# A change to a kernel

A Trainium2 kernel in raw Bass. Each change is traced through the code before it is run; then its result is given, and at the end why.

## The inputs

From the reference program:

~~~python
D_MODEL = 1024
BATCH = 1
SEQ = 256
DEPTH = 2
CHUNK = 64
N_MIXERS = 2
HEAD_SIZE = 64
N_HEADS = D_MODEL // HEAD_SIZE
D_FF = 4 * D_MODEL
CONV_WIDTH = 3
D_DECAY_LORA = 64
D_AAA_LORA = 64
D_MV_LORA = 32
D_GATE_LORA = 160
N_CONV_LAYERS = (DEPTH + 1) // 2
N_RWKV_LAYERS = DEPTH // 2
N_VRES = max(N_RWKV_LAYERS - 1, 0)
N_MOD = 6
NORM_EPS = 1e-6
GN_EPS = 64e-5
Q_BLOCK = 128
HEAD_DIM = 64
A_HEADS = D_MODEL // HEAD_DIM
A_KV_HEADS = 4
IDX_HEADS = 8
IDX_DIM = 64
TOPK_MAX = 256
B_HEADS = D_MODEL // HEAD_DIM
D_FF_2 = 4 * D_MODEL
ROPE_THETA = 10000.0
EPS = 1e-6
N_A = DEPTH // 2
N_B = DEPTH - N_A
A_Q = A_HEADS * HEAD_DIM
A_KV = A_KV_HEADS * HEAD_DIM
A_QI = IDX_HEADS * IDX_DIM
A_IN = A_Q + 2 * A_KV + A_QI + IDX_DIM + IDX_HEADS
A_SPLITS = [A_Q, A_Q + A_KV, A_Q + 2 * A_KV, A_Q + 2 * A_KV + A_QI, A_Q + 2 * A_KV + A_QI + IDX_DIM]
B_QK = B_HEADS * HEAD_DIM
B_KV_IN = 2 * B_QK + B_HEADS
_drawn_inputs = setup_inputs
def setup_inputs(seed=0):
    out = dict(first_inputs(seed))
    for name, value in second_inputs(seed + 1).items():
        if name != "x":
            out[name + "_2"] = value
    return out
def setup_inputs(seed=0):
    import zlib
    import numpy as np
    out = dict(_drawn_inputs(seed))
    spreads = {}
    factors = {'rw_w1': 6.603,
     'rw_w2': 5.769,
     'rw_a0': 2.797,
     'rw_a1': 3.127,
     'rw_a2': 2.884,
     'rw_ln_w': 2.964,
     'rw_ln_b': 4.306,
     'g_kv_2': 29.45,
     'g_attn_b_2': 28.976,
     'g_mlp_2': 4.816,
     'g_final_2': 30.468}
    for name, (base, spread) in spreads.items():
        noise = np.random.default_rng([zlib.crc32(name.encode()), seed]).standard_normal(out[name].shape)
        drawn = base * np.exp(spread * noise) if base else spread * noise
        out[name] = __import__('jax').numpy.asarray(drawn.astype(out[name].dtype))
    for name, factor in factors.items():
        out[name] = (out[name] * factor).astype(out[name].dtype)
    return out
~~~

## The kernel

This version passes the check below. Parts that the changes do not touch are left out, as marked.

~~~python
from contextlib import ExitStack
import concourse.bass as bass
import numpy as np
from concourse import mybir
ALU = mybir.AluOpType
ACT = mybir.ActivationFunctionType
F32 = mybir.dt.float32
F32R = mybir.dt.float32r
AX_X = mybir.AxisListType.X
P = 128
SEQ = 256
D = 1024
KT = D // P
# ... lines 14 to 16 left out
HD = 64
# ... lines 18 to 26 left out
RD, RA, RG = 64, 64, 160
# ... lines 28 to 32 left out
VEC_ADA_B, VEC_NORM_G, VEC_CONV_W, VEC_MU = 0, 96, 128, 152
VEC_W0, VEC_A0, VEC_KK, VEC_KA, VEC_RK, VEC_LNW, VEC_LNB = 200, 208, 216, 224, 232, 240, 248
VEC_C, VEC_FINAL, VEC_GA, VEC_GKV, VEC_GB, VEC_GMLP, VEC_GFIN = 256, 264, 272, 280, 288, 296, 312
N_VEC = 320
# ... lines 37 to 41 left out
CONST_COLS, CONST_AT = {}, [0]
# ... lines 43 to 49 left out
def constant_table():
    t = np.zeros((P, N_CONST), np.float32)
    def put(name, a):
        lo, hi = CONST_COLS[name]
# ... lines 54 to 82 left out
def build(nc, A, out):
    with ExitStack() as ctx:
        sems = {}
        def sem(name):
            if name not in sems:
                sems[name] = ctx.enter_context(nc.semaphore(name))
            return sems[name]
# ... lines 90 to 95 left out
        def at(name, shape, off, dt=F32):
            return nc.alloc_sbuf_tensor_at(name, shape, dt, offset=off)
        def new(name, shape, dt=F32):
            return at(name, shape, here(4 * int(np.prod(shape[1:]))), dt)
        FM = [P, KT, SEQ]
        FMB = 4 * KT * SEQ
# ... lines 102 to 109 left out
        tmp = new("tmp", FM)
        sq = new("sq", FM)
        r_off = [here(FMB) for _ in range(6)]
# ... lines 113 to 117 left out
        vecT = new("vecT", [P, N_VEC])
# ... lines 119 to 123 left out
        def c_(name):
            lo, hi = CONST_COLS[name]
            i = max(i for i in range(3) if CONST_AT[i] <= lo)
            return const[i][:, lo - CONST_AT[i]:hi - CONST_AT[i]]
# ... lines 128 to 132 left out
        QUERY = (slice(0, P), slice(P, PACK))
        x_in = at("x_in", [P, QT, D], scr_off)
        vec_in = at("vec_in", [P, 3, P], scr_off + 8192)
        ada_off = act_off + [tmp_off] + r_off[0:5]
        ada_buf = [at(f"ada_buf{i}", [P, 2, D], o) for i, o in enumerate(ada_off)]
        ada_row = [at(f"ada_row{i}", [P, 2 * P], r_off[5] + 1024 * i) for i in range(2)]
# ... lines 139 to 144 left out
        zf = [at(f"zf{i}", [P, 2, SEQ], scr_off + 12 * 1024 + 2048 * i) for i in range(2)]
        relu_b = [at(f"relu{i}", [P, 2, SEQ], scr_off + 16 * 1024 + 2048 * i) for i in range(2)]
        RW = [at(f"rw{i}", FM, r_off[i]) for i in range(6)]
        rw_r, rw_k, rw_v, rw_c, rw_a, rw_kk = RW
        lora1 = at("lora1", [P, KT, RD + RA + RG], scr_off)
        lora_w2 = at("lora_w2", [P, D], scr_off + 9216)
        lora_a2 = lora_w2
# ... lines 152 to 158 stand in the diff
        def pair_new(name, shape, dt=F32):
            off = act_off[0] + next_at[0]
            next_at[0] += 4 * int(np.prod(shape[1:]))
            assert next_at[0] <= 4 * FMB
            return at(name, shape, off)
        def scratch_new(name, shape):
            off = scr_off + next_at[1]
# ... lines 166 to 178 left out
        y_wkv, g_wkv = tmp, sq
        q_fm = at("q_fm", FM, r_off[0])
        kA_fm = at("kA_fm", [P, 2, SEQ], r_off[1])
        k_dup = at("k_dup", [P, KV_HEADS, SEQ], r_off[1] + 2048)
        qi_fm = at("qi_fm", [P, 4, SEQ], r_off[2])
        ki_fm = at("ki_fm", [P, 1, SEQ], r_off[2] + 4096)
        vA_tok = at("vA_tok", [P, QT, 256], r_off[2] + 5120)
# ... lines 186 to 210 left out
        acc = [ctx.enter_context(nc.psum_tensor(f"acc{i}", [P, 2, SEQ], F32)) for i in range(4)]
        un = [ctx.enter_context(nc.psum_tensor(f"un{i}", [P, 2, SEQ], F32)) for i in range(2)]
        stat_ps = ctx.enter_context(nc.psum_tensor("stat_ps", [P, 2, SEQ], F32))
        misc = ctx.enter_context(nc.psum_tensor("misc", [P, 2, SEQ], F32))
# ... lines 215 to 230 left out
        def cols(w, c0, n=UC, r0=0):
# ... lines 232 to 278 left out
        W_HALF = (slice(0, KT // 2), slice(KT // 2, KT))
# ... lines 280 to 282 left out
        V_MLP = [17]
        V_RKV = V_MLP[0] + 16
# ... lines 285 to 294 left out
        N_CONV, N_MLP0, N_RW, N_MLP1, N_FIN1, N_A, N_MLP2, N_B, N_MLP3, N_OUT = range(10)
# ... lines 296 to 300 left out
        const_in, const_b_in, x_loaded, vec_loaded, lora_loaded, bf_loaded = (sem(n) for n in ("const_in", "const_b_in", "x_loaded", "vec_loaded", "lora_loaded", "bf_loaded"))
        landed = [sem(f"unit_landed{i}") for i in range(NSTAGE)]
        hi_made, lo_made, unit_done, un_free = (sem(n) for n in ("hi_made", "lo_made", "unit_done", "un_free"))
        VEC_DMAS = 2
        def freed(v):
            return v + 1 if v < V_X else v - 3
        ADA_SETS = 12
        ADA_PIECES = 4
        N_ADA = ADA_SETS * ADA_PIECES
# ... lines 310 to 356 left out
        ada_used, ada_copied, ada_turned, ada_added = (sem(n) for n in ("ada_used", "ada_copied", "ada_turned", "ada_added"))
        const_mid_in = sem("const_mid_in")
        @block.sync
        def _(sp):
            sp.dma_start(vec_in[:, 0:2, :], A["vec_table"][0:2 * P].rearrange("(t r) q -> r t q", r=P)).then_inc(vec_loaded, 16)
            sp.dma_start(vec_in[0:N_VEC - 2 * P, 2, :], A["vec_table"][2 * P:]).then_inc(vec_loaded, 16)
            sp.dma_start(const[0][:], A["const_table"][:, CONST_AT[0]:CONST_AT[1]]).then_inc(const_in, 16)
            sp.dma_start(x_in[:], A["x"][0].rearrange("(a p) d -> p a d", p=P)).then_inc(x_loaded, 16)
            def load_unit(u):
                if u >= NSTAGE:
                    sp.wait_ge(lo_made, 2 * (u - NSTAGE + 1))
                for lo, hi, src in units[u]:
                    sp.dma_start(stage[u % NSTAGE][:, :, lo:hi], src).then_inc(landed[u % NSTAGE], 32 // len(units[u]))
            def load_piece(k):
                if k >= ADA_ONCE + ADA_RING:
                    sp.wait_ge(ada_used, k - ADA_RING + 1)
                sp.dma_start(ada_buf[ada_slot(k)][:], ada_src(k)).then_inc(ada_landed[ada_slot(k) - ADA_ONCE], 16)
            for k in range(ADA_FIRST):
                if k == ADA_FIRST - 1:
                    load_unit(0)
                sp.dma_start(ada_buf[ada_slot(k)][:], ada_src(k)).then_inc(ada_first_landed[k], 16)
# ... lines 378 to 388 stand in the diff
                    sp.dma_start(lora_g2b[:, :], A["rw_g2"][0, P:RG, :]).then_inc(lora_loaded, 16)
                if u == U_MLP[1] + UPD:
                    sp.wait_ge(sem("x_ready"), 8 * N_MLP1 + 8)
                    sp.dma_start(const[2][:], A["const_table"][:, CONST_AT[2]:]).then_inc(const_b_in, 16)
                if u == U_F:
                    sp.wait_ge(sem("x_ready"), 8 * N_MLP2 + 8)
                    sp.dma_start(b_f[:], A["b_f_2"].rearrange("(h a) -> h a", a=1)).then_inc(bf_loaded, 16)
# ... lines 396 to 399 left out
                elif u > NSTAGE and u + 8 < N_ADA:
                    load_piece(u + 8)
            out_v = out[0].rearrange("(a p) d -> p a d", p=P)
            sp.wait_ge(un_free, freed(V_OUT + 3))
            sp.dma_start(out_v, out_tok[:]).then_inc(sem("stored"), 16)
            sp.wait_ge(sem("stored"), 16)
        tp_done, x_ready = sem("tp_done"), sem("x_ready")
# ... lines 407 to 413 stand in the diff
        cum_ready, exp_ready, built = (sem(n) for n in ("cum_ready", "exp_ready", "built"))
        g_done, tok_done, tok_out, inv_ready, lak_ready, v_built, end_ready = (
            sem(n) for n in ("g_done", "tok_done", "tok_out", "inv_ready", "lak_ready", "v_built", "end_ready"))
        x1_done, x1_out, nm_ready, t1_done, t1_out, dx_done = (sem(n) for n in ("x1_done", "x1_out", "nm_ready", "t1_done", "t1_out", "dx_done"))
        rhs_done, rhs_out, u_done, u_out, y_done, y_out, s_done, state_ready = (
            sem(n) for n in ("rhs_done", "rhs_out", "u_done", "u_out", "y_done", "y_out", "s_done", "state_ready"))
        rk_ready, gn_mean_done, yc_ready, ycsq_ready, gn_var_done, gv_root, bonus_done, bonus_ready, bonus_shifted, bonus_gated, weighed, scaled, group_done, last_done = (
# ... lines 421 to 429 left out
        @block.gpsimd
        def _(pool):
            G = nc.gpsimd
            chain = sem("pool_chain")
            count = [0]
            def link(ins):
# ... lines 436 to 450 stand in the diff
            pool.wait_ge(sem("bd_zeroed"), 1)
            pool.wait_ge(sem("rw_ready"), 1)
            pool.wait_ge(un_free, freed(V_RKV + 7))
            wc = w_cum[:].rearrange("p (c s) -> p c s", c=CHUNKS)
            wi = w_inv[:].rearrange("p (c s) -> p c s", c=CHUNKS)
            def in_chunks(m, p, lo, hi):
                return m[lo:hi, p, :].rearrange("p (c s) -> p c s", c=CHUNKS)
            def build_bk(p):
# ... lines 459 to 463 left out
                for h, (lo, hi) in enumerate(((0, HD), (HD, P))):
                    o = CHUNK * h
                    G.tensor_tensor(b_bd[lo:hi, :, o:o + CHUNK], in_chunks(rw_a, p, lo, hi), wi[lo:hi], ALU.mult)
                    link(G.tensor_tensor(k_bd[lo:hi, :, o:o + CHUNK], in_chunks(rw_k, p, lo, hi), wi[lo:hi], ALU.mult))
            def build_ar(p):
# ... lines 469 to 473 left out
                for h, (lo, hi) in enumerate(((0, HD), (HD, P))):
                    o = CHUNK * h
                    nkk = in_chunks(rw_kk, p, lo, hi)
                    G.tensor_copy(m[lo:hi, :, o:o + 1], nkk[:, :, 0:1])
                    link(G.tensor_tensor(m[lo:hi, :, o + 1:o + CHUNK], nkk[:, :, 1:CHUNK], wc[lo:hi, :, 0:CHUNK - 1], ALU.mult))
                G.tensor_tensor(m[:, :, P:P + CHUNK], in_chunks(rw_r, p, 0, P), wc, ALU.mult).then_inc(sem("built"), 1)
            def gate_products(p):
                spread = lambda vec: vecT[:, vec + p:vec + p + 1].to_broadcast([P, SEQ])
                link(G.tensor_tensor(rw_c[:, p, :], rw_r[:, p, :], rw_k[:, p, :], ALU.mult))
                G.tensor_tensor(rw_c[:, p, :], rw_c[:, p, :], spread(VEC_RK), ALU.mult).then_inc(rk_ready, 1)
                if p == 0:
                    pool.wait_ge(lora2_out, 20)
                G.tensor_tensor(rw_k[:, p, :], g_wkv[:, p, :], spread(VEC_LNW), ALU.mult).then_inc(sem("gate_weighed"), 1)
# ... lines 487 to 503 left out
            for step, j in GROUP_POOL:
                if step == "weigh":
                    pool.wait_ge(yc_ready, j + 1)
                    t = slice(*GN_GROUPS[j])
                    G.tensor_tensor(rw_k[:, t, :], y_wkv[:, t, :], rw_k[:, t, :], ALU.mult).then_inc(weighed, 1)
                elif step == "gate":
                    pool.wait_ge(bonus_shifted, j + 1)
                    t = slice(2 * j, 2 * j + 2)
                    G.tensor_tensor(rw_v[:, t, :], rw_v[:, t, :], g_wkv[:, t, :], ALU.mult).then_inc(bonus_gated, 1)
                else:
# ... lines 514 to 516 left out
                    G.tensor_tensor(rw_k[:, t, :], rw_k[:, t, :], rw_v[:, t, :], ALU.add).then_inc(group_done, 1)
            def odd_lows(n):
                for k in range(1, KT, 2):
                    pool.wait_ge(h_hi_made, H_BASE[n] + k + 1)
                    G.tensor_tensor(h_lo[:, k, :], tmp[:, k, :], h_hi[:, k, :].bitcast(F32), ALU.subtract).then_inc(h_odd_made, 1)
            odd_lows(N_A)
            pool.wait_ge(const_b_in, 16)
            for r in range(N_ROPE):
# ... lines 525 to 527 left out
                else:
                    pool.wait_ge(un_free, freed(V_A + ROPE_USE[r]))
# ... lines 530 to 545 left out
        def _(act):
            A_ = nc.scalar.activation
            def split_half(u, s):
# ... lines 549 to 555 left out
                half = W_HALF[s]
# ... lines 557 to 562 left out
            def link(ins):
                count[0] += 1
                ins.then_inc(chain, 1)
                act.wait_ge(chain, count[0])
            def load_tables(set_id):
                act.add_instruction(mybir.InstLoadActFuncSet(name=nc.get_next_instruction_name(), engine=mybir.EngineType.Activation,
                                                             ins=[], outs=[], act_func_set_id=set_id))
            def square(n, t):
# ... lines 571 to 573 left out
                A_(sq[:, t, :], x[:, t, :], ACT.Square).then_inc(sq_ready, 1)
# ... lines 575 to 586 left out
            def norm_root(n):
                act.wait_ge(stat_done, n + 1)
                A_(rstd[:, 1, :], stat_ps[:, 0, :], ACT.Ln, bias=eps_norm).then_inc(log_done, 1)
                act.wait_ge(log_done, n + 1)
                A_(rstd[:, 2, :], rstd[:, 1, :], ACT.Exp, scale=-0.5).then_inc(root_ready, 1)
            def norm_split(base, hi, shift):
                for t in range(KT):
                    act.wait_ge(normed, base + t + 1)
                    if shift is None:
                        A_(hi[:, t, :], tmp[:, t, :], ACT.Copy).then_inc(h_hi_made, 1)
                    else:
                        A_(hi[:, t, :], tmp[:, t, :], ACT.Identity, bias=shift[:, t:t + 1]).then_inc(h_hi_made, 1)
            def z_split(zc, j):
                act.wait_ge(zf_ready, zf_count(zc))
                A_(z_hi[:, 2 * j:2 * j + 2, :], zf[zc % 2][:], ACT.Copy).then_inc(z_hi_made, 1)
            def evac(u, v, dst, scale=1.0):
                act.wait_ge(unit_done, u + 1)
                A_(dst, un[v % 2][:], ACT.Copy, scale=scale).then_inc(un_free, 1)
# ... lines 605 to 627 left out
            def copy_set(s):
                if s is None:
                    return
                act.wait_ge(ada_used, ADA_PIECES * (s + 1))
                if s >= 2:
                    act.wait_ge(ada_turned, s - 1)
                A_(ada_row[s % 2][:], ada_sums(s)[:, s % 2, :], ACT.Copy).then_inc(ada_copied, 1)
            load_tables(6)
            act.wait_ge(un_free, freed(V_VEC))
            A_(small[:, 8:16], vecT[:, VEC_C:VEC_C + KT], ACT.Exp, scale=-1.0).then_inc(silu_e, 1)
# ... lines 638 to 643 left out
            for j in range(12):
                if j < 8:
                    dst = (b_gate if j < 4 else tmp)[:, 2 * (j % 4):2 * (j % 4) + 2, :]
# ... lines 647 to 651 left out
            last_splits(U_CONV_OUT, N_MLP0)
            copy_set(ada_set_copied_at(S_OUT + UPD - 1))
            norm_split(H_BASE[N_MLP0], h_hi, mods[0][:, 24:32])
            mlp(0, N_RW)
            mix_dst = (h_hi, z_hi, h_hi)
            def mix_split(m):
                act.wait_ge(mix_ready, m + 1)
                A_(mix_dst[m // KT][:, m % KT, :], mixf[:, m % 4, :], ACT.Copy).then_inc(mix_hi, 1)
            for t in range(KT + 2):
                if t < KT:
                    act.wait_ge(hs_normed, t + 1)
                    A_(tmp[:, t, :], tmp[:, t, :], ACT.Identity, bias=mods[1][:, t:t + 1]).then_inc(hs_shifted, 1)
# ... lines 664 to 666 left out
                mix_split(m)
            def wkv_build(p):
                if p:
                    act.wait_ge(built, p)
                A_(w_cum[:], rw_c[:, p, :], ACT.Exp, scale=-DECAY).then_inc(exp_ready, 1)
                A_(w_inv[:], rw_c[:, p, :], ACT.Exp, scale=DECAY).then_inc(exp_ready, 1)
                if p:
                    act.wait_ge(tok_done, 3 * p - 2)
                else:
                    act.wait_ge(sem("bd_zeroed"), 1)
                v = rw_v[:, p, :].rearrange("p (c s) -> p c s", c=CHUNKS)
# ... lines 678 to 699 stand in the diff
                split(U_RWK + j + 2)
# ... lines 701 to 714 stand in the diff
                if j == 6:
                    load_tables(6)
                    for k in range(4):
                        s2 = slice(2 * k, 2 * k + 2)
                        act.wait_ge(ss_ready, k + 1)
# ... lines 720 to 734 stand in the diff
                    t = slice(*GN_GROUPS[j])
                    act.wait_ge(yc_ready, j + 1)
                    A_(rw_kk[:, t, :], y_wkv[:, t, :], ACT.Square).then_inc(ycsq_ready, 1)
                elif step == "root":
                    t = slice(*GN_GROUPS[j])
                    act.wait_ge(gn_var_done, j + 1)
                    link(A_(rw_kk[:, t, :], gn_bank[j][:, 0:GN_GROUPS[j][1] - GN_GROUPS[j][0], :], ACT.Ln, bias=eps_group))
                    link(A_(rw_kk[:, t, :], rw_kk[:, t, :], ACT.Exp, scale=-0.5))
                    A_(rw_r[:, t, :], rw_kk[:, t, :], ACT.Square).then_inc(gv_root, 1)
                else:
                    act.wait_ge(bonus_ready, j + 1)
                    for t in (2 * j, 2 * j + 1):
                        ins = A_(rw_v[:, t, :], rw_v[:, t, :], ACT.Identity, bias=vecT[:, VEC_LNB + t:VEC_LNB + t + 1])
                    ins.then_inc(bonus_shifted, 1)
            for slot in range(PAIRS + 1):
                for n, (step, p, j, h) in enumerate(wkv_steps(slot)):
                    half = slice(2 * h, 2 * h + 2)
                    if step == "tok":
                        for m, (dst, src) in ((0, (v_tok, un[0])), (1, (b_tok, un[1]))) if h == 0 else ((2, (k_tok, un[0])),):
                            act.wait_ge(tok_done, 3 * p + m + 1)
                            A_(dst[p % 2][:], bank4(src), ACT.Copy).then_inc(tok_out, 1)
                    elif step == "x1":
                        act.wait_ge(x1_done, 2 * p + h + 1)
                        A_(inv_x[:, half, :], bank4(acc[h])[:, 0:2, :], ACT.Copy).then_inc(x1_out, 1)
                        if h == 1 and p + 1 < PAIRS:
                            wkv_build(p + 1)
                    elif step == "t1":
                        act.wait_ge(t1_done, 10 * p + 2 * (j - 1) + h + 1)
                        A_(t1[:, half, :], bank4(acc[h])[:, 0:2, :], ACT.Copy).then_inc(t1_out, 1)
                    elif step == "rhs":
                        act.wait_ge(rhs_done, CHUNKS * p + j + 1)
                        A_(wkv_rhs[:], stat_ps[:, 0, 0:P], ACT.Copy).then_inc(rhs_out, 1)
                    elif step == "u":
                        act.wait_ge(u_done, CHUNKS * p + j + 1)
                        A_(wkv_u[:], stat_ps[:, 0, 0:P], ACT.Copy).then_inc(u_out, 1)
                    for group in GROUP_ACT.get(n, ()) if slot == PAIRS else ():
                        group_step(*group)
            def rw_split(j):
# ... lines 773 to 775 left out
                A_(z_hi[:, 2 * j:2 * j + 2, :], rw_k[:, 2 * j:2 * j + 2, :], ACT.Copy).then_inc(z_hi_made, 1)
# ... lines 777 to 786 left out
            def attention(kind, z0):
                b = HEADS * kind
                for i in range(HEADS + 6):
# ... lines 790 to 796 left out
                    if 1 <= i <= HEADS:
                        k = i - 1
                        act.wait_ge(sum_ready, b + k + 1)
                        A_(probs[k % NA][:, QUERY[0]], probs[k % NA][:, QUERY[0]], ACT.Copy, scale=stat[k % NA][:, 4:5]).then_inc(p0_ready, 1)
                    if 2 <= i < HEADS + 2:
# ... lines 802 to 805 left out
                        A_(probs_t[k % 2][:], flat((stat_ps, misc)[k % 2])[:, 0:3 * P]
                           .rearrange("p (c q) -> p c q", c=3), ACT.Copy).then_inc(pt_out, 1)
# ... lines 808 to 811 left out
            def rope_load(u, v, r, n, scale=1.0, signal=None):
# ... lines 813 to 815 left out
                A_(rope_in[r % 2][:, 0:n, :], un[v % 2][:, 0:n, :], ACT.Copy, scale=scale).then_inc(signal or un_free, 1)
            rope_load(U_KI, V_A, ROPE_KI, 1, signal=ki_loaded)
            split(U_KI + 2)
            act.wait_ge(un_free, freed(V_A))
# ... lines 820 to 824 left out
            def score_relus(qt):
                act.wait_ge(score_done, qt + 1)
                for n in range(IDX_HEADS // 2):
# ... lines 828 to 830 left out
                    A_(score_r[n % 2][:, :, 0:KEYS[qt]], acc[n][:, :, 0:KEYS[qt]], ACT.Relu).then_inc(score_relu, 1)
# ... lines 832 to 872 left out
        def _(dve):
# ... lines 874 to 876 left out
            def link(ins):
                count[0] += 1
                ins.then_inc(chain, 1)
                dve.wait_ge(chain, count[0])
            def split_half(u, s):
# ... lines 882 to 885 left out
                half = W_HALF[s]
# ... lines 887 to 985 left out
            def add_set(s):
# ... lines 987 to 991 left out
                c0 = 8 * (s % 6)
# ... lines 993 to 1008 left out
            for j in range(12):
                if j < 8:
                    split(U_CONV_IN + j + 2)
                else:
# ... lines 1013 to 1015 left out
                    dve.wait_ge(un_free, freed(V_CONV + 7))
                    V.tensor_tensor(u_pad[:, t0:t0 + 2, 2:PADT], un[(V_CONV + j) % 2][:], tmp[:, t0:t0 + 2, :], ALU.mult).then_inc(un_free, 1)
                    dve.wait_ge(un_free, freed(V_CONV + j))
# ... lines 1019 to 1045 left out
            def mix_in(m):
                if m >= 4:
                    dve.wait_ge(mix_lo, m - 3)
                mix(mixf[:, m % 4, :], m % KT, mix_mu[m // KT]).then_inc(mix_ready, 1)
            def mix_low(m):
                hi, lo = mix_dst[m // KT]
                if m == KT:
                    dve.wait_ge(mix_lo, KT)
                dve.wait_ge(mix_hi, m + 1)
                V.tensor_tensor(lo[:, m % KT, :], mixf[:, m % 4, :], hi[:, m % KT, :].bitcast(F32), ALU.subtract).then_inc(mix_lo, 1)
            for t in range(KT + 1):
                if t < KT:
                    norm_mul(tmp, t, gain[:, 2, :]).then_inc(hs_normed, 1)
                if 1 <= t <= KT:
# ... lines 1060 to 1062 left out
                    V.tensor_scalar(sq[:, k, 0:1], tmp[:, k, 0:1], -1.0, None, ALU.mult).then_inc(xx_ready, 1)
                    dve.wait_ge(xx_ready, k + 1)
                    mix_in(k)
            def mixes(m0, m1):
                for m in range(m0, m1 + 2):
                    if m < m1:
                        mix_in(m)
                    if m - 2 >= m0:
# ... lines 1071 to 1073 left out
            for j in range(12):
# ... lines 1075 to 1078 left out
                if j == 4:
                    dve.wait_ge(un_free, freed(V_RKV + 3))
                    dve.wait_ge(mix_lo, 3 * KT)
                    for k in range(4):
                        for t in (2 * k, 2 * k + 1):
                            ins = V.tensor_scalar(rw_kk[:, t, :], rw_k[:, t, :], vecT[:, VEC_KK + t:VEC_KK + t + 1], None, ALU.mult)
                        ins.then_inc(kk0_ready, 1)
                if j == 6:
                    for k in range(4):
                        dve.wait_ge(ss_done, k + 1)
                        V.tensor_scalar(tmp[:, 2 * k:2 * k + 2, :], acc[k][:], 1e-24, None, ALU.max).then_inc(ss_ready, 1)
                if j == 7:
                    dve.wait_ge(ss_ready, 4)
                    dve.wait_ge(ss_root, 4)
                    link(V.tensor_tensor(tmp[:], tmp[:], sq[:], ALU.mult))
                    link(V.tensor_tensor(tmp[:], tmp[:], sq[:], ALU.mult))
# ... lines 1095 to 1106 stand in the diff
                    V.scalar_tensor_tensor(out=rw_k[:], in0=tmp[:], scalar=1.0, in1=rw_k[:], op0=ALU.add, op1=ALU.mult)
                    V.scalar_tensor_tensor(out=rw_a[:], in0=rw_a[:], scalar=-1.0, in1=rw_kk[:], op0=ALU.mult, op1=ALU.mult).then_inc(sem("rw_ready"), 1)
            dve.wait_ge(unit_done, U_RWV + 4)
            dve.wait_ge(end_ready, 1)
            bc4 = lambda m, n: m.unsqueeze(1).to_broadcast([P, n, m.shape[-1]])
            def group_step(step, j):
                if step == "bonus":
                    t = slice(2 * j, 2 * j + 2)
                    dve.wait_ge(bonus_done, j + 1)
                    V.tensor_tensor(rw_v[:, t, :], bonus_bank[j][:], rw_v[:, t, :], ALU.mult).then_inc(bonus_ready, 1)
                    return
                t, bank = slice(*GN_GROUPS[j]), gn_bank[j][:, 0:GN_GROUPS[j][1] - GN_GROUPS[j][0], :]
# ... lines 1119 to 1121 left out
                else:
                    dve.wait_ge(gv_root, j + 1)
                    s, r = rw_a[:, t, :], rw_kk[:, t, :]
                    link(V.scalar_tensor_tensor(out=s, in0=bank, scalar=GN_EPS, in1=rw_r[:, t, :], op0=ALU.add, op1=ALU.mult))
                    link(V.scalar_tensor_tensor(out=s, in0=s, scalar=-3.0, in1=r, op0=ALU.add, op1=ALU.mult))
                    dve.wait_ge(weighed, j + 1)
                    V.scalar_tensor_tensor(out=rw_k[:, t, :], in0=rw_k[:, t, :], scalar=-0.5, in1=s, op0=ALU.mult, op1=ALU.mult).then_inc(scaled, 1)
            for slot in range(PAIRS + 1):
                for n, (step, p, j, h) in enumerate(wkv_steps(slot)):
                    half, half2 = slice(2 * h, 2 * h + 2), slice(2 * P * h, 2 * P * (h + 1))
                    xt = inv_t[p % 2]
                    if step == "gram":
# ... lines 1134 to 1136 left out
                        V.tensor_tensor(n_t[:, half, :], raw_n, bc4(c_("before"), 2), ALU.mult)
                        V.tensor_tensor(n_m[0][:, half, :], raw_n, bc4(level_t[:, 1, :], 2), ALU.mult)
                        link(V.tensor_tensor(lrb_t[p % 2][:, half, :], acc[h][:, :, P:P + CHUNK], bc4(c_("upto"), 2), ALU.mult))
                        V.tensor_tensor(xt[:, half, :], xt[:, half, :], bc4(ident, 2), ALU.add).then_inc(inv_ready, 1)
                    elif step == "tok":
                        raw_k = acc[2 + h]
                        V.tensor_tensor(lak_t[p % 2][:, half, :], raw_k[:, :, 0:P], bc4(c_("before"), 2), ALU.mult)
                        V.tensor_tensor(lrk_t[p % 2][:, half, :], raw_k[:, :, P:P + CHUNK], bc4(c_("upto"), 2), ALU.mult).then_inc(lak_ready, 1)
# ... lines 1145 to 1179 left out
            V.tensor_tensor(rw_k[:, KT - 1, :], rw_k[:, KT - 1, :], rw_v[:, KT - 1, :], ALU.add).then_inc(last_done, 1)
# ... lines 1181 to 1188 left out
            for t in range(KT):
                norm_mul(x, t, vecT[:, VEC_FINAL:VEC_FINAL + KT]).then_inc(x_ready, 1)
            def rope(r, n, dst):
# ... lines 1192 to 1194 left out
                V.tensor_tensor(dst, dst, rope_c[:, 0:n, :], ALU.add).then_inc(rope_done, 1)
# ... lines 1196 to 1231 left out
            def scores(qt):
                dst = score[:, QUERY[qt]]
# ... lines 1234 to 1315 left out
        def _(pe):
            MM = nc.tensor.matmul
# ... lines 1318 to 1368 left out
            def h_ready(base):
                def ready(kt):
                    if kt % 2 and base in H_ODD_ON_POOL:
                        pe.wait_ge(h_odd_made, KT // 2 * H_ODD_ON_POOL.index(base) + kt // 2 + 1)
                    else:
                        pe.wait_ge(h_lo_made, base + kt + 1)
                return ready
            def z_ready(zc):
                return lambda kt: pe.wait_ge(z_lo_made, zc + kt // 2 + 1) if kt % 2 == 0 else None
            def ada_products(k):
# ... lines 1379 to 1391 left out
                ins.then_inc(ada_used, 1)
# ... lines 1393 to 1430 left out
            for j in range(4):
                if j == 1:
                    pe.wait_ge(un_free, freed(V_VEC))
                if j >= 2:
                    pe.wait_ge(x_ready, 2 * (j - 1))
# ... lines 1436 to 1441 left out
                ada_products(k)
            turn_set(0)
            turn_set(1)
            for j in range(12):
                free_bank(V_CONV + j)
                unit(U_CONV_IN + j, un[(V_CONV + j) % 2], (h_hi, h_lo), h_ready(H_BASE[N_CONV]) if j == 0 else None)
# ... lines 1448 to 1486 stand in the diff
                        for m in range(2):
                            ins = MM(acc[k][:, m, :], head_ones, tmp[:, 2 * k + m, :], start=True, stop=True)
                        ins.then_inc(ss_done, 1)
# ... lines 1490 to 1496 stand in the diff
                            ins.then_inc(lora2_done, 1)
            pe.wait_ge(lora2_out, 20)
            pe.wait_ge(un_free, freed(V_RKV + 11))
            def group_step(step, j):
                if step == "bonus":
                    pe.wait_ge(inv_ready, 12 * PAIRS)
# ... lines 1503 to 1505 left out
                    for m in range(2):
                        ins = MM(bonus_bank[j][:, m, :], head_ones, rw_c[:, 2 * j + m, :], start=True, stop=True)
# ... lines 1508 to 1513 left out
                for m, t in enumerate(range(*GN_GROUPS[j])):
                    ins = MM(gn_bank[j][:, m, :], head_mean, (y_wkv if step == "mean" else rw_kk)[:, t, :], start=True, stop=True)
                ins.then_inc(gn_mean_done if step == "mean" else gn_var_done, 1)
            for slot in range(PAIRS + 1):
                for n, (step, p, j, h) in enumerate(wkv_steps(slot)):
                    half = (2 * h, 2 * h + 1)
# ... lines 1520 to 1561 left out
                    else:
                        c, i, q = j, CHUNKS * p + j, p % 2
                        before = state[(c - 1) % 2]
                        if step == "rhs":
                            out_ = stat_ps[:, 0, 0:P]
# ... lines 1567 to 1569 left out
                            MM(out_, lak_t[q][:, c, :], v_tok[q][:, c, :], start=(c == 0), stop=True).then_inc(rhs_done, 1)
                        elif step == "u":
                            pe.wait_ge(rhs_out, i + 1)
                            pe.wait_ge(inv_ready, 12 * p + 11 + h)
                            MM(stat_ps[:, 0, 0:P], xt[:, c, :], wkv_rhs[:], start=True, stop=True).then_inc(u_done, 1)
                        else:
                            pe.wait_ge(u_out, i + 1)
                            if c < CHUNKS - 1:
                                MM(stat_ps[:, 0, 0:P], b_tok[q][:, c, :], wkv_u[:], start=True, stop=False)
                                MM(stat_ps[:, 0, 0:P], k_tok[q][:, c, :], v_tok[q][:, c, :], start=False, stop=True).then_inc(s_done, 1)
# ... lines 1580 to 1585 left out
                            MM(y, v_tok[q][:, c, :], lrk_t[q][:, c, :], start=False, stop=True).then_inc(y_done, 1)
# ... lines 1587 to 1599 left out
            def attention(kind, k_of, v_of):
                b = HEADS * kind
                for i in range(-3, HEADS + 1):
                    k = i + 3
                    if k < HEADS:
                        lo = HD * (k % 2)
# ... lines 1606 to 1612 left out
                    if 0 <= i < HEADS:
# ... lines 1614 to 1617 left out
                        dst = flat((stat_ps, misc)[i % 2])
# ... lines 1619 to 1621 left out
                    if i >= 1:
                        h = i - 1
                        lo = HD * (h % 2)
# ... lines 1625 to 1651 left out
            def index_scores(qt):
# ... lines 1653 to 1656 left out
                for h in range(IDX_HEADS):
                    lo = HD * (h % 2)
# ... lines 1659 to 1740 left out
~~~

## The check

Each version is built for the chip and then run in the instruction-level simulator with its race detector on. The run must end, and the outputs must be finite and agree with the reference within bounds. A version can fail by a data race, a semaphore race, a deadlock, NaN or inf, wrong values, a read of memory that it has not written, or a refusal by the build. The simulator fills memory that was never written with NaN and refuses most reads of bytes that still belong to an earlier tile. The race detector takes semaphore waits and drains, with what follows from them, as order. Queue order serves between TensorE's matmuls and transposes, except in the row-tile case below; on another engine it does not order a compute instruction's write after an earlier compute instruction's read, whatever the distance. It also counts as data races, when nothing orders them, two engines on one PSUM bank and 32-partition quadrant, reads included; two matmuls from different row tiles of one tiling mode into one bank and quadrant; and two Pool instructions in which different Q7 cores both read or both write the same 16 partitions, the cores being counted from each operand's start partition. A wait on an engine's compute instruction covers its earlier compute instructions. Most reads of SBUF or PSUM bytes last written under another tensor's name are refused, padding included.

## Change 1, to the kernel above

~~~diff
--- before.py
+++ after.py
@@ -152,7 +152,8 @@
         lora_g2a = at("lora_g2a", [P, D], scr_off + 14336)
         lora_g2b = at("lora_g2b", [32, D], scr_off + 18432)
         lora_h = at("lora_h", [P, 4, SEQ], scr_off + 22528)
-        lora_in_w, lora_in_a, lora_in_g = rw_c, rw_a, rw_v
+        lora1_mu = at("lora1_mu", [P, KT, RD + RA + RG], r_off[3])
+        LORA_COLS = ((0, RD, 1), (RD, RD + RA, 4), (RD + RA, RD + RA + RG, 5))
         mixf = at("mixf", [P, 4, SEQ], r_off[5])
         BD = [P, CHUNKS, P]
         next_at = [0, 0]
@@ -378,11 +379,11 @@
             for u in range(1, NU):
                 if u == U_MLP[0] + 8:
                     sp.dma_start(const[1][:], A["const_table"][:, CONST_AT[1]:CONST_AT[2]]).then_inc(sem("const_mid_in"), 16)
+                    sp.wait_ge(sem("x_ready"), 8 * N_MLP0 + 8)
+                    for (lo, hi, _), name in zip(LORA_COLS, ("rw_w1", "rw_a1", "rw_g1")):
+                        sp.dma_start(lora1[:, :, lo:hi], A[name][0].rearrange("(t p) n -> p t n", p=P)).then_inc(sem("lora1_loaded"), 16)
                 if u == U_RWK + NSTAGE:
                     sp.wait_ge(sem("x_ready"), 8 * N_RW + 8)
-                    sp.dma_start(lora1[:, :, 0:RD], A["rw_w1"][0].rearrange("(t p) n -> p t n", p=P)).then_inc(lora_loaded, 16)
-                    sp.dma_start(lora1[:, :, RD:RD + RA], A["rw_a1"][0].rearrange("(t p) n -> p t n", p=P)).then_inc(lora_loaded, 16)
-                    sp.dma_start(lora1[:, :, RD + RA:], A["rw_g1"][0].rearrange("(t p) n -> p t n", p=P)).then_inc(lora_loaded, 16)
                     sp.dma_start(lora_w2[0:RD, :], A["rw_w2"][0]).then_inc(lora_loaded, 16)
                     sp.dma_start(lora_w2[RD:RD + RA, :], A["rw_a2"][0]).then_inc(lora_loaded, 16)
                     sp.dma_start(lora_g2a[:, :], A["rw_g2"][0, 0:P, :]).then_inc(lora_loaded, 16)
@@ -407,7 +408,7 @@
         sq_ready, stat_done, log_done, ms_ready, root_ready = (sem(n) for n in ("sq_ready", "stat_done", "log_done", "ms_ready", "root_ready"))
         normed, h_hi_made, h_lo_made, h_odd_made = (sem(n) for n in ("normed", "h_hi_made", "h_lo_made", "h_odd_made"))
         zf_ready, z_hi_made, z_lo_made, relu_ready = (sem(n) for n in ("zf_ready", "z_hi_made", "z_lo_made", "relu_ready"))
-        lora_mixed, lora1_done, lora1_out, lora2_done, lora2_out = (sem(n) for n in ("lora_mixed", "lora1_done", "lora1_out", "lora2_done", "lora2_out"))
+        lora1_scaled, lora1_done, lora1_out, lora2_done, lora2_out = (sem(n) for n in ("lora1_scaled", "lora1_done", "lora1_out", "lora2_done", "lora2_out"))
         hs_normed, hs_shifted, xx_ready, mix_ready, mix_hi, mix_lo = (
             sem(n) for n in ("hs_normed", "hs_shifted", "xx_ready", "mix_ready", "mix_hi", "mix_lo"))
         kk0_ready, kksq_ready, ss_done, ss_ready, ss_root = (sem(n) for n in ("kk0_ready", "kksq_ready", "ss_done", "ss_ready", "ss_root"))
@@ -436,15 +437,15 @@
                 count[0] += 1
                 ins.then_inc(chain, 1)
                 pool.wait_ge(chain, count[0])
+            pool.wait_ge(sem("lora1_loaded"), 16 * 3)
+            pool.wait_ge(ada_used, N_ADA)
+            for lo, hi, which in LORA_COLS:
+                mu = vecT[:, VEC_MU + 8 * which:VEC_MU + 8 * which + 8].unsqueeze(2).to_broadcast([P, KT, hi - lo])
+                G.tensor_tensor(lora1_mu[:, :, lo:hi], lora1[:, :, lo:hi], mu, ALU.mult).then_inc(lora1_scaled, 1)
             for m in range(KT):
                 pool.wait_ge(mix_hi, m + 1)
                 G.tensor_tensor(h_lo[:, m, :], mixf[:, m % 4, :], h_hi[:, m, :].bitcast(F32), ALU.subtract).then_inc(mix_lo, 1)
-            pool.wait_ge(sem("xx_ready"), KT)
-            for dst, which in ((lora_in_w, 1), (lora_in_a, 4), (lora_in_g, 5)):
-                mu = vecT[:, VEC_MU + 8 * which:VEC_MU + 8 * which + 8].unsqueeze(2).to_broadcast([P, KT, SEQ])
-                link(G.tensor_tensor(dst[:], sq[:], mu, ALU.mult))
-                G.tensor_tensor(dst[:], dst[:], tmp[:], ALU.add).then_inc(sem("lora_mixed"), 1)
-            pool.wait_ge(sem("lora2_done"), 8)
+            pool.wait_ge(sem("lora2_done"), 4)
             for m in (b_bd, k_bd, v_bd, ar[0], ar[1]):
                 ins = G.memset(m[:], 0.0)
             ins.then_inc(sem("bd_zeroed"), 1)
@@ -678,22 +679,21 @@
                 A_(v_bd[0:HD, :, 0:CHUNK], v[0:HD], ACT.Copy)
                 A_(v_bd[HD:P, :, CHUNK:P], v[HD:P], ACT.Copy).then_inc(v_built, 1)
             def lora1_outs(n):
-                if n == 0:
-                    load_tables(2)
                 act.wait_ge(lora1_done, n + 1)
                 if n == 0:
                     A_(lora_h[0:RD, 0, :], acc[0][0:RD, 0, :], ACT.Tanh).then_inc(lora1_out, 1)
                 elif n == 1:
-                    A_(lora_h[RD:RD + RA, 1, :], acc[1][RD:RD + RA, 0, :], ACT.Copy).then_inc(lora1_out, 1)
+                    A_(lora_h[RD:RD + RA, 1, :], acc[0][RD:RD + RA, 0, :], ACT.Copy).then_inc(lora1_out, 1)
                 else:
-                    A_(lora_h[:, 2, :], acc[2][:, 0, :], ACT.Sigmoid).then_inc(lora1_out, 1)
-                    A_(lora_h[0:RG - P, 3, :], acc[3][0:RG - P, 0, :], ACT.Sigmoid).then_inc(lora1_out, 1)
-            def lora2_outs(which):
-                dst, vec = ((rw_a, VEC_A0), (rw_c, VEC_W0))[which]
-                for t in range(KT):
-                    if t % 2 == 0:
-                        act.wait_ge(lora2_done, 4 * which + t // 2 + 1)
-                    A_(dst[:, t, :], acc[t // 2][:, t % 2, :], ACT.Sigmoid, bias=vecT[:, vec + t:vec + t + 1]).then_inc(lora2_out, 1)
+                    A_(lora_h[:, 2, :], acc[1][:, 0, :], ACT.Sigmoid).then_inc(lora1_out, 1)
+                    A_(lora_h[0:RG - P, 3, :], acc[2][0:RG - P, 0, :], ACT.Sigmoid).then_inc(lora1_out, 1)
+            def lora2_outs(half):
+                for n in range(4):
+                    t = 4 * half + n
+                    if n % 2 == 0:
+                        act.wait_ge(lora2_done, 2 * half + n // 2 + 1)
+                    A_(rw_a[:, t, :], acc[n // 2][:, n % 2, :], ACT.Sigmoid, bias=vecT[:, VEC_A0 + t:VEC_A0 + t + 1]).then_inc(lora2_out, 1)
+                    A_(rw_c[:, t, :], acc[2 + n // 2][:, n % 2, :], ACT.Sigmoid, bias=vecT[:, VEC_W0 + t:VEC_W0 + t + 1]).then_inc(lora2_out, 1)
             for j in range(12):
                 dst = (rw_k, rw_r, rw_v)[j // 4]
                 evac(U_RWK + j, V_RKV + j, dst[:, 2 * (j % 4):2 * (j % 4) + 2, :])
@@ -701,14 +701,13 @@
                 if j == 3:
                     for m in range(2 * KT, 3 * KT):
                         mix_split(m)
-                if 3 <= j <= 5:
-                    lora1_outs(j - 3)
-                if j == 7:
+                if j == 0:
                     load_tables(2)
-                if 7 <= j <= 8:
-                    lora2_outs(j - 7)
+                    for n in range(3):
+                        lora1_outs(n)
+                if 1 <= j <= 2:
+                    lora2_outs(j - 1)
                 if j == 5:
-                    act.wait_ge(lora_mixed, 3)
                     for k in range(4):
                         act.wait_ge(kk0_ready, k + 1)
                         A_(tmp[:, 2 * k:2 * k + 2, :], rw_kk[:, 2 * k:2 * k + 2, :], ACT.Square).then_inc(kksq_ready, 1)
@@ -720,15 +719,14 @@
                         link(A_(sq[:, s2, :], tmp[:, s2, :], ACT.Ln))
                         A_(sq[:, s2, :], sq[:, s2, :], ACT.Exp, scale=-0.5).then_inc(ss_root, 1)
                 if j == 9:
-                    load_tables(6)
                     act.wait_ge(cum_ready, 1)
-                    act.wait_ge(lora2_done, 12)
+                    act.wait_ge(lora2_done, 8)
                     A_(w_end[:], rw_c[:].rearrange("p t (c s) -> p t c s", c=CHUNKS)[:, :, :, CHUNK - 1], ACT.Exp, scale=-DECAY).then_inc(end_ready, 1)
                     wkv_build(0)
                 if j == 10:
                     act.wait_ge(sem("rw_ready"), 1)
                     for k in range(4):
-                        act.wait_ge(lora2_done, 8 + k + 1)
+                        act.wait_ge(lora2_done, 4 + k + 1)
                         A_(g_wkv[:, 2 * k:2 * k + 2, :], acc[k][:], ACT.Copy).then_inc(lora2_out, 1)
             def group_step(step, j):
                 if step == "square":
@@ -1095,12 +1093,13 @@
                 if j == 8:
                     link(V.scalar_tensor_tensor(out=tmp[:], in0=tmp[:], scalar=-3.0, in1=sq[:], op0=ALU.add, op1=ALU.mult))
                     link(V.scalar_tensor_tensor(out=rw_kk[:], in0=rw_kk[:], scalar=0.5, in1=tmp[:], op0=ALU.mult, op1=ALU.mult))
-                if j == 9:
+                if j == 3:
                     dve.wait_ge(lora2_out, 16)
                     dve.wait_ge(const_mid_in, 16)
                     for t in range(KT):
                         ins = V.tensor_tensor_scan(rw_c[:, t, :], c_("resets"), rw_c[:, t, :], 0.0, ALU.mult, ALU.add)
                     ins.then_inc(cum_ready, 1)
+                if j == 9:
                     for t in range(KT):
                         ins = V.tensor_scalar(tmp[:, t, :], rw_a[:, t, :], -1.0, vecT[:, VEC_KA + t:VEC_KA + t + 1], ALU.add, ALU.mult)
                     link(ins)
@@ -1448,39 +1447,41 @@
                 ada_piece(S_CONV + j)
             last_units(U_CONV_OUT, N_MLP0, z_ready(Z_CONV))
             mlp(0, N_MLP0, N_RW)
-            def lora1_products(n):
-                if n == 0:
-                    pe.wait_ge(lora_loaded, 16 * 7)
-                pe.wait_ge(lora_mixed, n + 1)
-                c0 = (0, RD, RD + RA)[n]
-                outs = ((acc[0][0:RD, 0, :], c0, RD),), ((acc[1][RD:RD + RA, 0, :], c0, RA),), ((acc[2][:, 0, :], c0, P), (acc[3][0:RG - P, 0, :], c0 + P, RG - P))
-                for out_, c, m in outs[n]:
-                    for t in range(KT):
-                        ins = MM(out_, lora1[:, t, c:c + m], (lora_in_w, lora_in_a, lora_in_g)[n][:, t, :], start=(t == 0), stop=(t == KT - 1))
-                ins.then_inc(lora1_done, 1)
-            def lora2_products(which):
-                rows_, w = ((slice(RD, RD + RA), lora_a2), (slice(0, RD), lora_w2))[which]
-                for t in range(KT):
-                    if t % 2 == 0:
-                        if which == 0:
-                            pe.wait_ge(ss_ready, t // 2 + 1)
-                        else:
-                            pe.wait_ge(lora2_out, t + 2)
-                    ins = MM(acc[t // 2][:, t % 2, :], w[rows_, P * t:P * t + P], lora_h[rows_, 1 - which, :], start=True, stop=True)
-                    if t % 2:
+            def lora1_products(t):
+                if t == 0:
+                    pe.wait_ge(lora1_scaled, 3)
+                pe.wait_ge(xx_ready, t + 1)
+                for out_, lo, hi in ((acc[0][:, 0, :], 0, P), (acc[1][:, 0, :], P, 2 * P), (acc[2][0:RG - P, 0, :], 2 * P, RD + RA + RG)):
+                    MM(out_, lora1[:, t, lo:hi], tmp[:, t, :], start=(t == 0), stop=False)
+                    ins = MM(out_, lora1_mu[:, t, lo:hi], sq[:, t, :], start=False, stop=(t == KT - 1))
+                    if t == KT - 1:
+                        ins.then_inc(lora1_done, 2 if lo == 0 else 1)
+            def lora2_products(half):
+                if half == 0:
+                    pe.wait_ge(lora_loaded, 16 * 4)
+                    pe.wait_ge(lora1_out, 4)
+                else:
+                    pe.wait_ge(lora2_out, 8)
+                for n in range(4):
+                    t = 4 * half + n
+                    MM(acc[n // 2][:, n % 2, :], lora_a2[RD:RD + RA, P * t:P * t + P], lora_h[RD:RD + RA, 1, :], start=True, stop=True)
+                    ins = MM(acc[2 + n // 2][:, n % 2, :], lora_w2[0:RD, P * t:P * t + P], lora_h[0:RD, 0, :], start=True, stop=True)
+                    if n % 2:
                         ins.then_inc(lora2_done, 1)
             def mix_done(m0):
-                return lambda kt: pe.wait_ge(mix_lo, m0 + kt + 1)
+                def ready(kt):
+                    if m0 == 0:
+                        lora1_products(kt)
+                    pe.wait_ge(mix_lo, m0 + kt + 1)
+                return ready
             for j in range(12):
                 free_bank(V_RKV + j)
                 unit(U_RWK + j, un[(V_RKV + j) % 2], ((h_hi, h_lo), (z_hi, z_lo), (h_hi, h_lo))[j // 4],
                      mix_done(KT * (j // 4)) if j % 4 == 0 else None)
-                if 3 <= j <= 5:
-                    lora1_products(j - 3)
-                if 7 <= j <= 8:
-                    lora2_products(j - 7)
+                if 1 <= j <= 2:
+                    lora2_products(j - 1)
                 if j == 6:
-                    pe.wait_ge(lora1_out, 4)
+                    pe.wait_ge(lora2_out, 16)
                     pe.wait_ge(const_mid_in, 16)
                     for k in range(4):
                         pe.wait_ge(kksq_ready, k + 1)
@@ -1490,7 +1491,7 @@
                 if j == 9:
                     for t in range(KT):
                         if t % 2 == 0:
-                            pe.wait_ge(lora2_out, KT + t + 2)
+                            pe.wait_ge(ss_ready, t // 2 + 1)
                         MM(acc[t // 2][:, t % 2, :], lora_g2a[:, P * t:P * t + P], lora_h[:, 2, :], start=True, stop=False)
                         ins = MM(acc[t // 2][:, t % 2, :], lora_g2b[:, P * t:P * t + P], lora_h[0:RG - P, 3, :], start=False, stop=True)
                         if t % 2:
~~~

### Trace

1. Hunks in order.
- Allocation: `lora1_mu` [P,8,288] fp32, 9216 B at `r_off[3]`; `LORA_COLS` added; the `lora_in_*` aliases go.
- SP: the three first-layer loads move to `u == U_MLP[0] + 8`, signalling `lora1_loaded`; four loads stay on `lora_loaded`.
- Semaphores: `lora_mixed` becomes `lora1_scaled`.
- Pool: scales the weights instead of mixing inputs; the memset gate goes from 8 to 4.
- Act: banks and counts of `lora1_outs`/`lora2_outs`, steps j=0..2, table loads, `lora2_done` thresholds.
- DVE: the scan moves to j=3.
- PE: lora1 goes inside unit U_RWK, lora2 to j=1,2, with new waits at j=6 and j=9.

2. Is the algebra kept? Old input was `sq*mu + tmp`, then multiplied by `lora1`. Now `lora1·tmp` plus `(mu*lora1)·sq` accumulate in one group. Mu varies with partition and t only, and `unsqueeze(2).to_broadcast([P, KT, hi - lo])` has that form. Columns are 0:64 w (mu 1), 64:128 a (mu 4), 128:288 g (mu 5), as before. Outputs: `acc[0]` rows 0:64 are w and 64:128 are a; `acc[1]` takes g's first 128 and `acc[2][0:32]` the last 32. Act's reads match. The values agree algebraically.

3. PSUM groups: `start=(t == 0)` appears once in each of three banks (each `acc[i]` is 2*256*4 = 2048 B, one bank). The Trainium skill on PSUM says `first_mm` clears bits only in its own bank and written quadrants. The unit accumulates in `un`, so interleaving does not disturb it. `stop` falls on t=7 only.

4. Does `lora1_done` cover `acc[2]`? At t=7 the increments are 2, 1, 1, reaching 2, 3, 4. Act's n=2 waits only for `n + 1` = 3, then reads both `acc[1]` and `acc[2]`. Taken alone, that wait lets the read of `acc[2]` overlap its last matmul. Act at j=0, however, first runs `evac(U_RWK + j, ...)`, whose `act.wait_ge(unit_done, u + 1)` names unit U_RWK. The lora1 products are issued by that unit's `ready(kt)` callback, and after lora1 at kt=7 come `pe.wait_ge(mix_lo, m0 + kt + 1)` and the unit's own matmuls. The TensorE skill page states that matmuls start and complete in program order, so `unit_done` covers all 48 lora1 matmuls. The weak wait is harmless. The body of `unit` is left out; its calling `ready` once for each kt cannot be checked.

5. PE inputs. `xx_ready >= t+1` follows DVE's write of `sq[:, k, 0:1]`; the preceding lines are left out, but the following `mix_in(k)` relies on the same state of `tmp` and `sq`. `lora1_scaled >= 3` follows all three Pool products, themselves after `lora1_loaded >= 48` (three full DMAs). Both matrices are thus loaded and scaled before the first product.

6. Bytes of `lora1_mu`. 9216 exceeds FMB = 8192, so 1024 B spill beyond `r_off[3]`; the six successive `here(FMB)` calls put `r_off[4]` there, i.e. `rw_a[:, 0, :]`. Earlier tenants are ada buffers (`r_off[0:5]`); Pool's `ada_used >= N_ADA` = 48 covers PE's reads of them. Later tenants `rw_c` and `rw_a` are written by `lora2_outs`, after `unit_done` of U_RWK and `lora2_done`. No overlap in time remains. vecT is covered too: PE waits `freed(V_VEC)` before later ada pieces.

7. Can `ada_used >= 48` hang? U_RWK now needs Pool, which needs all pieces. Loads end at u+8 = 47, and `evac` at j=0 writes `rw_k` over ada buffer space, which suggests all pieces finish before. The piece schedule is partly left out; the printed lines show no later piece after `mlp(0, N_MLP0, N_RW)`.

8. SP's new wait: `x_ready >= 8*1+8` = 16 at U_MLP[0]+8. Conv-out needs units below U_MLP[0], loaded already, and pieces have been loaded well ahead. PE and DVE can reach 16 without this SP iteration. `lora1` occupies `scr_off` 0..9216, away from zf (12288 on) and relu (16384 on), so MLP use of those is untouched. Lines 139 to 144 hide any other tenant; `x_in` and `vec_in` are long dead.

9. lora2 at j=1. `lora_loaded >= 64`: w2, a2, g2a, g2b are four DMAs of 16. They are issued at u = U_RWK+NSTAGE, after loading the previous unit, which required only `lo_made` 2*U_RWK, so splits below U_RWK. Unit 0's completion is not awaited in a circle. `lora1_out >= 4` counts 1+1+2. Good.

10. Row tiles: a-products use rows 64:128 into `acc[0..1]`, w-products rows 0:64 into `acc[2..3]`. Different row tiles never share a bank here. Half 1 waits `lora2_out >= 8` before rewriting; Act's waits 1,2,3,4 follow the odd n, each after both products of that pair. While Act reads `acc[0]`,`acc[2]`, PE writes `acc[1]`,`acc[3]`. Bank collision is excluded.

11. Cross-engine progress: Act j=0 splits U_RWK+2 before lora1, j=1 splits +3 before lora2; PE reaches j=1 and j=2; Act j=2 brings `lora2_out` to 16; DVE j=3 proceeds. No cycle appears.

12. Thresholds: lora2_done totals 4+4 = 8; Act uses 8 and `4 + k + 1`. lora2_out is 8+8+4 = 20, matching the kept waits for 20. PE j=6 waits 16 before `acc` is reused; j=9 waits `ss_ready`, DVE's last read of each bank.

13. Removed `lora_mixed` wait at Act j=5: tmp's readers are now PE, covered by `unit_done`, and DVE, covered by `kk0_ready`. DVE's j=9 read of `rw_a` stays behind its j=3 wait for 16. The scan's c_("resets") keeps `const_mid_in`.

14. Pool memset after `lora2_done >= 4`: lora1, w2 and a2 reads are complete, and Pool's own earlier reads of `lora1` are ordered through `lora1_scaled` and PE. It now runs around j=2; the placement of the BD tensors is left out. Five of them take 3*2048 + 2*3072 = 12288 B if `ar` is 192 wide, fitting below g2a at 14336 if they lie in scratch.

15. Tables: set 2 at j=0 serves Tanh and Sigmoid through j=2; set 6 at j=6 serves Ln and Exp, and no set 2 follows, so dropping the j=9 load is sound.

16. Weighing: no fault stands on the printed lines. The riskiest access is Act's read of `acc[2]` behind a wait one short, closed by `act.wait_ge(unit_done, u + 1)` in `evac`. Residual risk lies in the hidden body of `unit` and the scratch layout. The forecast is a pass.

Verdict before the run: it passes the check (chance of passing: 80 in 100).

### Result

The version failed with a data race.

~~~text
RaceCondition: Single-core race (core 0)
READ(rw2_97) without proper synchronization with prior op WRITE(rw2_97) which is Activation instruction #292, but this READ is only synchronized with Activation instructions through #291.
Prior Instruction I-1658 : ACT Activation wait:S[unit_done]>=57 out=[dt.float32@rw2_97_set:[[2048, 128], [1, 512]]] in=[dt.float32@un1_set:[[512, 128], [1, 512]], 0, 1, 0] func=ActivationFunctionType.Copy  update:S[un_free]++1
Current Instruction I-1675 : ACT Activation wait:S[bd_zeroed]>=1 out=[dt.float32@v_bd_129_set:[[512, 64], [128, 4], [1, 64]]] in=[dt.float32@rw2_97_set:[[2048, 64], [1, 256]], 0, 1, 0] func=ActivationFunctionType.Copy 
~~~

## Trying a fix

Activation instruction I-1675 reads `rw_v` (`rw2_97`) into `v_bd` inside `wkv_build(0)`. I-1658, Activation #292, is the `evac` that wrote those columns: it reads `un1`, and with `V_RKV` = 33 and destination `rw_v` it is j = 8, for `unit_done` 57. The read is ordered only through #291. Before the change, `lora2_outs` ran behind that `evac`, DVE's j = 9 scan waited `lora2_out` 16, and Act's `cum_ready` wait thus covered it. The change moved these to Act j = 2 and DVE j = 3, so `cum_ready` now precedes #292. `lora2_done` 8 follows PE's unit j = 9, whose same-bank predecessor is only j = 7. Act queue order is no read-after-write order. A wait on Act's own `un_free`, directly before `wkv_build(0)`, supplies it without moving the scan back. Later pairs follow PE's `freed(V_RKV + 11)` wait.

~~~diff
--- before.py
+++ after.py
@@ -723,4 +723,5 @@
                     act.wait_ge(lora2_done, 8)
                     A_(w_end[:], rw_c[:].rearrange("p t (c s) -> p t c s", c=CHUNKS)[:, :, :, CHUNK - 1], ACT.Exp, scale=-DECAY).then_inc(end_ready, 1)
+                    act.wait_ge(un_free, freed(V_RKV + 9))
                     wkv_build(0)
                 if j == 10:
~~~

`un_free` at `freed(V_RKV + 9)` is reached by the `evac` at the top of the same iteration, so it covers both j = 8 and j = 9. All counted increments are already issued, and the next one, at j = 10, follows the wait; neither a deadlock nor a semaphore race should arise. DVE's j = 9 reads of `rw_a` and `rw_k` keep earlier waits. What remains is a second race that this one hid, around the scratch tensors in left-out lines. Chance of passing: 84 in 100.

The patched version passed the check.

The run confirms that Act's unordered read of `rw_v` was the fault and that no second one was hidden, though nothing was run on a chip. The patch cures it and keeps the change whole. One sentence of the try is too broad: of the old `lora2_outs` calls only `lora2_outs(1)`, at j = 8, ran behind the `evac` of j = 8, while `lora2_outs(0)` ran at j = 7; the count of 16 needs the later call, so the cover stands as told. That PE's unit j = 9 reaches back only to j = 7 rests on `free_bank`, whose body is left out; the message agrees with it. It orders slightly more than needed: the read needs only the `evac` of j = 8, whereas `freed(V_RKV + 9)` also awaits that of j = 9, and the two Exp instructions, which do not read `rw_v`, stand behind it too.

## Why change 1 failed

The deciding rule is the check's: outside TensorE, queue order does not order a read after the same engine's own write, so a semaphore wait or a drain, or what follows from one, has to cover the write. Before the change there was a second cover besides `cum_ready`: `lora2_done` >= 12 followed PE's last j = 9 wait, `KT + t + 2` = 16 at t = 6. That wait became one on `ss_ready`.

Whether a chip would read stale data is not settled. The Trainium skill on VectorE measures stale same-engine reads between consecutive DVE operations, removed there by one intervening operation; here several Act instructions intervene.

The trace in hindsight. Step 13 stopped short: it examined DVE's operands and `const_mid_in` but never asked what else waited on `cum_ready`. Step 12 took Act's 8 in place of 12 as a matter of totals and PE's j=9 wait on `ss_ready` as a matter of banks. Both hold as such, but with PE's `lora2_out` waits gone from j=9, the count of 8 no longer implies Act's evac at j=8. Step 14 holds: the memset did move earlier, but no cover of this read was lost by that, because the old gate, `lora2_done` >= 8, reached back through `lora2_out` only to Act's j=7. Step 16's "no fault stands on the printed lines" was false, and its riskiest access, `acc[2]`, was not the fault.

The printed code was enough to raise the question, though the bodies of `free_bank` and `split` and DVE's lines 1075 to 1078 are left out: `rw_v` is the evac destination for j=8 to 11, `v = rw_v[:, p, :]` is read at j=9, and on the printed lines none of the three waits before it traces back to the evac of j=8, which the message bears out. Step 4 used exactly this sort of transitive argument for `acc[2]`, but no step applied it to this read of Act's own write.

To carry over. When a change moves a producer earlier, or lowers or replaces a wait, list every access that the old wait ordered by implication, including the waiting engine's reads of its own earlier writes outside TensorE, and find a remaining wait or drain that covers each one.
